# A change to a kernel

A Trainium2 kernel in raw Bass. Each change is traced through the code before it is run; then its result is given, and at the end why.

## The inputs

From the reference program:

~~~python
D_MODEL = 1024
BATCH = 1
SEQ = 1024
DEPTH = 1
ATTN_HEADS = 8
ATTN_HEAD_DIM = 64
ATTN_V_DIM = 2 * ATTN_HEAD_DIM
ATTN_WIDTH = ATTN_HEADS * 2 * ATTN_HEAD_DIM
Q_BLOCK = 128
CONV_WIDTH = 512
CONV_K = 3
POOL_WINDOWS = (2, 4, 8, 16)
POOL_GROUP = 128
POOL_WIDTH = POOL_GROUP * len(POOL_WINDOWS)
N_BRANCH = 3
D_FF = -(-8 * D_MODEL // (3 * 256)) * 256
EPS = 1e-6
OFF_Q = 0
OFF_K = OFF_Q + ATTN_WIDTH
OFF_V = OFF_K + ATTN_WIDTH
OFF_CB = OFF_V + ATTN_WIDTH
OFF_CC = OFF_CB + CONV_WIDTH
OFF_CH = OFF_CC + CONV_WIDTH
OFF_POOL = OFF_CH + CONV_WIDTH
OFF_GATE = OFF_POOL + POOL_WIDTH
IN_COLS = OFF_GATE + N_BRANCH * D_MODEL
kernel_name = "hybrid_diffattn_conv_pool_gated"
_drawn_inputs = setup_inputs
def setup_inputs(seed: int = 0) -> dict:
    key = jax.random.key(seed)
    ks = jax.random.split(key, 24)
    f32 = jnp.float32
    nrm = lambda k, shape, fan_in: jax.random.normal(k, shape, f32) * fan_in ** -0.5
    gain = lambda k, shape: 1.0 + 0.02 * jax.random.normal(k, shape, f32)
    L, D = DEPTH, D_MODEL
    return {
        "x": jax.random.normal(ks[0], (BATCH, SEQ, D), f32),
        "g_pre_mix": gain(ks[1], (L, D)),
        "w_in": nrm(ks[2], (L, D, IN_COLS), D),
        "b_gate": 0.02 * jax.random.normal(ks[3], (L, N_BRANCH * D), f32),
        "lambda_q1": 0.1 * jax.random.normal(ks[4], (L, ATTN_HEAD_DIM), f32),
        "lambda_k1": 0.1 * jax.random.normal(ks[5], (L, ATTN_HEAD_DIM), f32),
        "lambda_q2": 0.1 * jax.random.normal(ks[6], (L, ATTN_HEAD_DIM), f32),
        "lambda_k2": 0.1 * jax.random.normal(ks[7], (L, ATTN_HEAD_DIM), f32),
        "subln_g": gain(ks[8], (L, ATTN_V_DIM)),
        "w_attn_proj": nrm(ks[9], (L, ATTN_WIDTH, D), ATTN_WIDTH),
        "conv_w": nrm(ks[10], (L, CONV_K, CONV_WIDTH), CONV_K),
        "w_conv_proj": nrm(ks[11], (L, CONV_WIDTH, D), CONV_WIDTH),
        "pool_w": nrm(ks[12], (L, len(POOL_WINDOWS), POOL_GROUP, POOL_GROUP), POOL_GROUP),
        "pool_scale": 1.0 + 0.1 * jax.random.normal(ks[13], (L, POOL_WIDTH), f32),
        "w_pool_proj": nrm(ks[14], (L, POOL_WIDTH, D), POOL_WIDTH),
        "w_out": nrm(ks[15], (L, D, D), D),
        "g_post_mix": gain(ks[16], (L, D)),
        "g_pre_ffn": gain(ks[17], (L, D)),
        "w_gate_up": nrm(ks[18], (L, D, 2 * D_FF), D),
        "w_down": nrm(ks[19], (L, D_FF, D), D_FF),
        "g_post_ffn": gain(ks[20], (L, D)),
    }
def setup_inputs(seed=0):
    import zlib
    import numpy as np
    out = dict(_drawn_inputs(seed))
    spreads = {}
    factors = {'b_gate': 8.0,
     'lambda_k1': 4.161,
     'lambda_q2': 4.429,
     'subln_g': 6.254,
     'g_post_mix': 3.472,
     'g_pre_ffn': 3.462,
     'g_post_ffn': 18.538,
     'pool_scale': 2.692}
    for name, (base, spread) in spreads.items():
        noise = np.random.default_rng([zlib.crc32(name.encode()), seed]).standard_normal(out[name].shape)
        drawn = base * np.exp(spread * noise) if base else spread * noise
        out[name] = __import__('jax').numpy.asarray(drawn.astype(out[name].dtype))
    for name, factor in factors.items():
        out[name] = (out[name] * factor).astype(out[name].dtype)
    return out
~~~

## The kernel

This version passes the check below. Parts that the changes do not touch are left out, as marked.

~~~python
import math
from contextlib import ExitStack, contextmanager
import concourse.bass as bass
from concourse import mybir
F32 = mybir.dt.float32
F32R = mybir.dt.float32r
ALU = mybir.AluOpType
ACT = mybir.ActivationFunctionType
AX_X = mybir.AxisListType.X
P = 128
HALF = 512
EPS = 1e-6
# ... lines 13 to 32 left out
    before = {c: c.first for c in advance}
# ... lines 34 to 47 left out
def build(nc, x, g_pre_mix, w_in, b_gate, lambda_q1, lambda_k1, lambda_q2, lambda_k2, subln_g,
          w_attn_proj, conv_w, w_conv_proj, pool_w, pool_scale, w_pool_proj, w_out, g_post_mix,
          g_pre_ffn, w_gate_up, w_down, g_post_ffn, out):
    _, S, D = x.shape
# ... lines 52 to 56 left out
    KT = D // P
# ... lines 58 to 62 left out
    assert S == D == 2 * HALF and KT == TT == HEADS == 8 and HV == P and CT == len(WINDOWS) == 4 and FC == 11
    OFF_Q, OFF_K, OFF_V = 0, D, 2 * D
    OFF_CB = 3 * D
# ... lines 66 to 74 left out
    with ctx:
# ... lines 76 to 81 left out
        RF = R2 + 65536
# ... lines 83 to 96 left out
        w_o = at("w_o", [P, 2, KT, D], F32R, R2)
# ... lines 98 to 107 left out
        ff_sum = at("ff_sum", [P, TT, D], F32, R2 + 32768)
        w_v = at("w_v", [P, 2, KT, D], F32R, R2)
# ... lines 110 to 134 left out
        x_tile = at("x_tile", [P, 2, D], F32, RF)
        xs_tile = at("xs_tile", [P, 2, D], F32, RF + 8192)
        g_pre_mix_b = at("g_pre_mix_b", [P, D], F32, RF + 16384)
# ... lines 138 to 163 left out
        g_post_mix_b = at("g_post_mix_b", [P, D], F32, RM)
        g_pre_ffn_b = at("g_pre_ffn_b", [P, D], F32, RM + 4096)
        x1 = at("x1", [P, 2, D], F32, RM + 8192)
        row = at("row", [P, D], F32, RT)
        silu = at("silu", [P, S], F32, RM)
        hf_raw = at("hf_raw", [P, S], F32, RM + 4096)
        g_post_ffn_b = at("g_post_ffn_b", [P, D], F32, RM)
# ... lines 171 to 173 left out
        junk_ff = at("junk_ff", [P, D], F32, RM + 4096)
        ident = const("ident", [P, P])
        mask = const("mask", [P, 2, P])
# ... lines 177 to 184 left out
        rstd = const("rstd", [P, 2, 4])
# ... lines 186 to 197 left out
        ps = ctx.enter_context(nc.psum_tensor("ps", [P, 8, 512], F32))
# ... lines 199 to 206 left out
        v_dram = nc.dram_tensor("v_scratch", (2, S, D), F32).ap()
        y_dram = nc.dram_tensor("y_scratch", (HEADS, P, 2 * S), F32).ap()
        x1_dram = nc.dram_tensor("x1_scratch", (S, D), F32).ap()
        gate_dram = nc.dram_tensor("gate_scratch", (3 * D, S), F32).ap()
# ... lines 211 to 224 left out
        g1_landed, g2_landed, g3_landed = sem("g1_landed"), sem("g2_landed"), sem("g3_landed")
# ... lines 226 to 228 left out
        squared, rstd_ready, rows_ready = sem("squared"), sem("rstd_ready"), sem("rows_ready")
# ... lines 230 to 296 left out
        XQ = [("G", OFF_GATE + 6 * P, 6 * P)]
        for j in (0, 2):
            XQ += [("C", OFF_CC + j * P, j * P), ("H", OFF_CH + j * P, j * P), ("B", OFF_CB + j * P, j * P)]
        for j in (0, 2):
            XQ += [("U", OFF_POOL + j * P, j * P), ("G", OFF_GATE + D + j * P, D + j * P)]
        XQ += [("G", OFF_GATE + D + j * P, D + j * P) for j in (4, 6, 8, 10)]
# ... lines 303 to 309 left out
        def quads_of(kinds, q):
            return sum(kind in kinds for kind, _, _ in XQ[:q])
        def part_of(buf, c, half, pad=0):
# ... lines 313 to 325 left out
        S_ROW = {name: j for j, (name, _) in enumerate(DOWN)}
# ... lines 327 to 338 left out
                     ("B11", 2): (8, 11, grid[:, HH, 0:3, 0]), ("B21", 0): (0, 4, grid[:, LL, 0:4, 0]),
                     ("B21", 1): (4, 8, grid[:, HH, 4:8, 0]), ("B21", 2): (8, 11, grid[:, LL, 4:7, 0]),
                     ("B12", 0): (0, 4, grid[:, HH, 4:8, 1]), ("B12", 1): (4, 8, grid[:, LL, 4:8, 1]),
                     ("B12", 2): (8, 11, rf_pieces[:, 2:5]), ("B22", 0): (0, 4, rf_pieces[:, 5:9]),
                     ("B22", 1): (4, 7, rf_pieces[:, 9:12]), ("B22", 2): (7, 11, raw_pieces[:, 0:4])}
        def wd_wait(eng, name, c):
            eng.wait_ge(*wd_landed[name, [j for j in range(3) if c < WD_GROUPS[name, j][1]][0]])
        T_SUMS = [(14 + c, "T1", c) for c in range(FC)] + [(19 + c, "T2", c) for c in range(FC)]
        T_SUMS = sorted(T_SUMS, key=lambda made: made[0])
        T_SUMS += [(33 + c, "T3", c) for c in range(FC)] + [(44 + c, "T4", c) for c in range(FC)]
        T_NTH = {(name, c): j + 1 for j, (_, name, c) in enumerate(T_SUMS)}
        def s_piece(g):
            return rf_pieces[:, (12 + g % 6) % 16]
        def x1_tile(i):
            if i < 4:
                return grid[:, i // 2, 4 + 2 * (i % 2):6 + 2 * (i % 2), 1]
            return ring_pieces[:, 2 * (i - 4):2 * (i - 4) + 2]
        def v_part(m):
            return slice(2 * (m % 4), 2 * (m % 4) + 2), slice(HALF * (m // 4), HALF * (m // 4) + HALF)
        def first_tile(m):
            return raw_first[:, m, :] if m < 4 else raw[:, m - 4, :] if m < 6 else raw_last[:, m - 6, :]
        def wait_evacuated(eng, g, plus=0):
            eng.wait_ge(evacuated[g.slot(4, plus)], g.rounds(4, plus + 4))
        block = ctx.enter_context(nc.Block())
        @block.sync
        def _(sp):
            n = Count()
            def load(src, cols=P):
                slot = n.slot(2)
                wait_apart(sp, sp_passed, w_lo, n.at(-1))
                dst = raw[:, slot, :]
                if cols:
                    dst = dst.rearrange("p (k c) -> p k c", c=cols)[:, 0:src.shape[1], :]
                sp.dma_start(dst, src).then_inc(raw_landed[slot], 16)
                n.next()
            def tile_of(w, first, cols=P):
                return w[0].rearrange("(k p) c -> p k c", p=P)[:, :, bass.ds(first, cols)]
            def v_tile(m):
# ... lines 377 to 387 stand in the diff
                load(tile_of(w_in, OFF_K + P * h))
                load(tile_of(w_in, OFF_Q + P * h))
            with turns(sp, (HEADS - 2) // 2, {n: 4}) as it:
                for j in range(2):
                    load(tile_of(w_in, it * (2 * P) + (OFF_K + P * (2 + j))))
                    load(tile_of(w_in, it * (2 * P) + (OFF_Q + P * (2 + j))))
            for j in range(6):
                load(tile_of(w_in, OFF_GATE + P * j))
            for q, (kind, col, _) in enumerate(XQ):
                if q < 2:
                    for b in range(2):
                        sp.wait_ge(v_landed[b], 32 * HEADS // 2)
                    sp.wait_ge(tr_free[0], TT + HEADS * TT)
                    sp.wait_ge(tr_free[1], TT + HEADS * (TT + TT // 2))
                else:
                    sp.wait_ge(xt_lo, 7 * (q - 1))
                sp.dma_start(x_pair[q % 2][:, :, :], tile_of(w_in, col, 2 * P)).then_inc(x_pair_landed[q % 2], 16)
            sp.wait_ge(x_products, made(NQ - 1, "P1"))
            for j in range(4, 8):
                load(tile_of(w_in, OFF_GATE + 2 * D + P * j))
            for m in range(KT):
                load(tile_of(w_attn_proj, P * m))
                if m == 1:
                    load(pool_w[0].rearrange("g c d -> c g d"))
                if m == 5:
                    for b in range(4):
                        sp.wait_ge(conv_stored[b], 16 * 2)
                if m >= 5:
                    load(conv_dram[P * (m - 5):P * (m - 4), :], 0)
            load(tile_of(w_conv_proj, 0, 2 * P), 2 * P)
            load(conv_dram[P * 3:P * 4, :], 0)
            for j in range(KT):
                if j < 3:
                    load(tile_of(w_conv_proj, 2 * P * (j + 1), 2 * P), 2 * P)
                elif j < KT - 1:
                    load(tile_of(w_pool_proj, 2 * P * (j - 3), 2 * P), 2 * P)
                load(tile_of(w_out, P * j))
            load(tile_of(w_gate_up, 0))
# ... lines 426 to 441 left out
            def load_wd(name, j):
                c0, c1, dst = WD_GROUPS[name, j]
                rows = w_down[0].rearrange("(c f p) d -> f p c d", f=2, p=P)[int(name[1]) - 1]
                cols = slice(HALF * (int(name[2]) - 1), HALF * int(name[2]))
# ... lines 446 to 477 left out
            load_wd("B21", 1)
            load_wd("B21", 2)
            sp.wait_ge(products_done, LAST_QUAD + 6)
            load_s(6)
            load_s(7)
            load_wd("B12", 0)
            load_s(8)
            load_wd("B12", 1)
            load_s(9)
            load_wd("B12", 2)
            load_s(10)
            load_wd("B22", 0)
            load_s(11)
            sp.wait_ge(products_done, 7 * QUADS)
            load_wd("B22", 1)
            load_s(12)
            sp.wait_ge(t_lo, 7 * QUADS)
            load_wd("B22", 2)
            for g in range(13, STEPS):
                load_s(g)
            for i in range(TT - 1):
                sp.wait_ge(out_ready, i + 1)
                sp.dma_start(out[0, P * i:P * (i + 1), :], ff_sum[:, i, :]).then_inc(out_stored, 16)
            for half in range(2):
                sp.wait_ge(out_ready, TT + half)
                sp.dma_start(out[0, P * (TT - 1):, HALF * half:HALF * (half + 1)],
                             ff_sum[:, TT - 1, HALF * half:HALF * (half + 1)]).then_inc(out_stored, 16)
            sp.wait_ge(out_stored, 16 * (TT + 2))
        @block.gpsimd
        def _(pool):
            x_h = x[0]
            step, g = Count(), Count()
            def did(ins):
                ins.then_inc(pool_step, 1)
                step.next()
                pool.wait_ge(pool_step, step.at())
            def rstd_of(b, kind):
                pool.wait_ge(half_ready, 1)
                did(pool.tensor_scalar(rstd[:, b, kind:kind + 1], ssq[:, b, kind:kind + 1], 1.0 / D, EPS,
# ... lines 517 to 522 stand in the diff
            pool.memset(minus_half[:, :], -0.5).then_inc(half_ready, 1)
            def store_v(i):
                for half in range(2):
                    wait_evacuated(pool, g)
                    for a in range(2):
                        pool.dma_start(v_dram[a, P * i:P * (i + 1), HALF * half:HALF * (half + 1)],
                                       v_out[:, a, half, :].bitcast(F32)).then_inc(v_stored[2 * a + half], 16)
                    g.next()
            for i in range(TT):
                pool.wait_ge(squared, i + 1)
                if i >= 2:
                    pool.wait_ge(rows_ready, i)
                rstd_of(i % 2, 0)
                for j in (2, 3) if i == 1 else range(max(i + 2, 4), min(i + 3, TT)):
                    pool.wait_ge(rows_ready, j)
                    pool.dma_start(x_tile[:, j % 2, :], x_h[P * j:P * (j + 1), :]).then_inc(x_landed[j % 2], 16)
                if i == 1:
                    for n, lam in enumerate((lambda_q1, lambda_k1, lambda_q2, lambda_k2)):
                        pool.dma_start(lam_in[:, n, :], lam[0, :].partition_broadcast(P)).then_inc(lam_landed, 16)
                    pool.dma_start(g_sub[:, :], subln_g[0, :].partition_broadcast(P)).then_inc(lam_landed, 16)
                if i >= 2:
                    store_v(i - 2)
            for t0 in range(16):
                pool.memset(over_t[:, t0:t0 + 1], 1.0 / (t0 + 1)).then_inc(over_ready, 1)
            pool.wait_ge(over_ready, 16)
            for c in range(2):
                did(pool.memset(mask[:, c, :], 0.0))
                pool.affine_select(out=mask[:, c, :], in_=mask[:, c, :], compare_op=ALU.is_ge, fill=MASKED,
                                   base=0, pattern=[[-1, P]], channel_multiplier=1).then_inc(mask_ready, 1)
                pool.wait_ge(mask_ready, c + 1)
            store_v(TT - 2)
            store_v(TT - 1)
            def load_v(par, h):
                for a in range(2):
                    pool.dma_start(vh[:, par, a].bitcast(F32),
                                   v_dram[a].rearrange("(t p) c -> p t c", p=P)[:, :, bass.ds(h * HV, HV)])\
                        .then_inc(v_landed[par], 16)
            for b in range(4):
                pool.wait_ge(v_stored[b], 16 * TT)
# ... lines 562 to 571 left out
            def norm(i):
# ... lines 573 to 575 left out
                did(pool.tensor_scalar(o_scale[:, b:b + 1], o_ssq[:, b:b + 1], 1.0 / HV, EPS, ALU.mult, ALU.add))
                did(pool.tensor_tensor(o_scale[:, b:b + 1], o_scale[:, b:b + 1], minus_half[:, :], ALU.pow))
                pool.tensor_tensor(o_scale[:, b:b + 1], o_scale[:, b:b + 1], rsums[:, i % 4, 0:1], ALU.mult)\
# ... lines 579 to 621 left out
            for q, (kind, _, row0) in enumerate(XQ):
# ... lines 623 to 654 left out
            for j in range(4):
# ... lines 656 to 658 left out
                pool.dma_start(gate_dram[2 * D + P * (4 + j):2 * D + P * (5 + j), :], stage[:, j % 2, :])\
# ... lines 660 to 683 left out
            pool.dma_start(g_post_mix_b[:, :], g_post_mix[0, :].partition_broadcast(P)).then_inc(g2_landed, 16)
            gate_used(17)
            pool.dma_start(g_pre_ffn_b[:, :], g_pre_ffn[0, :].partition_broadcast(P)).then_inc(g2_landed, 16)
# ... lines 687 to 741 left out
            pool.dma_start(g_post_ffn_b[:, :], g_post_ffn[0, :].partition_broadcast(P)).then_inc(g3_landed, 16)
# ... lines 743 to 755 left out
            for i in range(4):
                pool.wait_ge(squared, 2 * TT + 4 + i + 1)
                pool.tensor_scalar(tail_sq[:, i:i + 1], tail_sq[:, i:i + 1], 1.0, D * EPS, ALU.mult, ALU.add)\
                    .then_inc(rstd_ready, 1)
            for i in range(4):
                pool.wait_ge(squared, 2 * TT + 8 + i + 1)
                pool.wait_ge(out_ready, 4 + i - 1)
                pool.wait_ge(rstd_ready, 3 * TT + 8)
                did(pool.tensor_tensor(rstd[:, i % 2, 3:4], ssq[:, i % 2, 3:4], tail_sq[:, i:i + 1], ALU.add))
                pool.tensor_tensor(rstd[:, i % 2, 3:4], rstd[:, i % 2, 3:4], minus_half[:, :], ALU.pow)\
                    .then_inc(rstd_ready, 1)
        @block.scalar
        def _(act):
            n, r, g, p = Count(), Count(), Count(), Count()
            tr = [Count(), Count()]
            junk = ps[:, 6:8, :].rearrange("p a b -> p (a b)")
            def copy(dst, src, **kw):
                return act.activation(dst, src, ACT.Copy, **kw)
            def split(dst, elems=1024, cols=0, free=None):
                slot = n.slot(2)
                act.wait_ge(raw_landed[slot], n.rounds(2, 2 - KT) * 16)
                if free:
                    wait_for(act, *free)
                src = raw[:, slot, 0:elems]
                copy(dst, src.rearrange("p (k c) -> p k c", c=cols) if cols else src).then_inc(w_hi, 1)
                n.next()
            def split_ring(free):
                split(ring[:, r.slot(2), HH, :], free=free)
                r.next()
            def split_next():
                split_ring((groups_done, g.at()))
            def transposed_hi(b, dst, blocks=4):
                wait_apart(act, act_passed, tr_done[b], tr[b].at(1))
                copy(dst, ps[:, TB[b], 0:P * blocks].rearrange("p (k t) -> p k t", t=P)).then_inc(tr_hi, 1)
                tr[b].next()
            def square_x(i):
                if i < 2:
                    act.wait_ge(x_first[i], 16)
                else:
                    act.wait_ge(x_landed[i % 2], 16 * (i // 2))
                wait_for(act, rstd_ready, i - 1)
                wait_for(act, squared, i)
                act.activation(junk, x_tile[:, i % 2, :], ACT.Square, accum_out=ssq[:, i % 2, 0:1])\
                    .then_inc(squared, 1)
# ... lines 800 to 815 stand in the diff
                    x_hi(i + 1)
                if i + 2 < TT:
                    square_x(i + 2)
                if i in (3, 5):
                    split_ring((w_lo, KT))
                if i == 3:
                    act.wait_ge(lam_dots, 2)
                    act.activation(lam_exp[:, :], lam_dot[:, :], ACT.Exp).then_inc(lam_exps, 1)
                for half in range(2):
                    act.wait_ge(groups_done, g.at(1))
                    for a in range(2):
                        wait_for(act, v_stored[2 * a + half], 16 * i)
                    copy(v_out[:, HH, half, :], ps[:, g.slot(4), :]).then_inc(v_high, 1)
                    g.next()
            t, heads_out = Count(), Count()
            def proj_hi_of(par, which, half, first=False):
                act.wait_ge(proj_done, p.at(1))
                copy((kt, qt)[which][:, par, HH, HALF * half:HALF * (half + 1)], ps[:, proj_bank(first, half), :],
                     scale=(1.0, HD ** -0.5)[which]).then_inc(proj_hi, 1)
                p.next()
            def raw_gates(which, half):
                act.wait_ge(proj_done, p.at(1))
                copy(gates_raw[:, which, HALF * half:HALF * (half + 1)], ps[:, PROJ_BANK, :]).then_inc(proj_lo, 1)
                p.next()
            def first_gates():
                act.wait_ge(diff_ready, HEADS * TT)
                act.wait_ge(small_landed, 16 * 5)
                act.wait_ge(proj_lo, p.at())
                for m in range(2):
                    act.activation(merged[:, m, :], gates_raw[:, m, :], ACT.Sigmoid, bias=bias_g[:, m:m + 1])\
                        .then_inc(gates_first, 1)
            def sigmoid_half(dst, bias_col):
                wait_apart(act, act_passed, groups_done, g.at(1))
                act.activation(dst, ps[:, g.slot(4), :], ACT.Sigmoid, bias=bias_col)\
                    .then_inc(evacuated[g.slot(4)], 1)
                g.next()
            def sigmoid(dst, bias_col):
                for half in range(2):
# ... lines 854 to 865 left out
            def take_u_lo(i):
                act.wait_ge(pv_done, t.at(-1))
                wait_for(act, u_ready, t.at(-2))
                copy(u_lo[:, :], ps[:, U_BANK, HV:2 * HV]).then_inc(u_lo_ready, 1)
# ... lines 870 to 943 left out
            def x_hi_of(name, q, summed=False):
# ... lines 945 to 950 left out
                copy(x_op[name][:, HH], src).then_inc(xt_hi, 1)
            def x_s_hi(kept):
                copy(s_op[kept][:, HH], s_raw[kept][:, LL]).then_inc(xs_hi, 1)
            def x_copy(dst, bank):
                copy(dst[:, :], ps[:, bank, :]).then_inc(x_copied, 1)
# ... lines 956 to 959 left out
            def direct_part(q):
                kind, _, row0 = XQ[q]
# ... lines 962 to 972 left out
                else:
                    done = copy(part, src)
# ... lines 975 to 1049 left out
            def pool_out(c):
                for half in range(2):
                    act.wait_ge(groups_done, g.at(1))
                    copy(yp[:, HH, c, HALF * half:HALF * (half + 1)], ps[:, g.slot(4), :],
                         scale=scale_p[:, c:c + 1]).then_inc(yp_hi, 1)
                    g.next()
            for m in range(KT):
# ... lines 1057 to 1059 left out
                if m < 4:
                    act.wait_ge(d_ready, 2 * m + 2)
                    copy(yp[:, HH, m, :], d_raw[:, :]).then_inc(d_hi, 1)
# ... lines 1063 to 1073 left out
            def merged_hi(i, newer=0):
                wait_apart(act, act_passed, groups_done, g.at(-newer))
                copy(ring[:, r.slot(2), HH, :].rearrange("p (k t) -> p k t", t=P),
# ... lines 1077 to 1081 left out
            def residual(b, i, first=False, last=False):
# ... lines 1083 to 1085 left out
                bank = g.slot(4)
                wait_for(act, x1_squared, tile.at())
                act.activation(junk, ps[:, bank:bank + 2, :].rearrange("p a b -> p (a b)"), ACT.Square,
# ... lines 1089 to 1115 left out
            def t_hi_of(name, b, summed=False):
# ... lines 1117 to 1122 left out
                copy(t_op[name][:, HH], src).then_inc(t_hi, 1)
            def bank_copy(dst, bank):
                copy(dst[:, :], ps[:, bank, :]).then_inc(copied, 1)
# ... lines 1126 to 1173 left out
            def op_hi_of(g):
# ... lines 1175 to 1178 left out
                copy(d_op[:, g % 4, 0, :], s_piece(g)).then_inc(op_hi, 1)
# ... lines 1180 to 1183 left out
                copy(d_op[:, g % 4, 2, :], wd_piece(t_name, c)).then_inc(op_hi, 1)
            def down_copy(product, tile0, col):
                for i in range(4):
                    act.wait_ge(down_done, 4 * FC * product + 4 * (FC - 1) + i + 1)
                    copy(ff_sum[:, tile0 + i, HALF * col:HALF * (col + 1)], ps[:, DOWN_BANKS[product][i], :])\
# ... lines 1189 to 1194 left out
            def s_hi_of(kept):
                copy(s_op[kept][:, HH], s_raw[kept][:, LL]).then_inc(s_hi, 1)
# ... lines 1197 to 1230 left out
            for g in range(4, STEPS):
# ... lines 1232 to 1248 left out
                if 6 * FC + 4 <= g < 6 * FC + 8:
                    i = g - 6 * FC - 4
                    act.wait_ge(down_added, 4 + i + 1)
                    act.wait_ge(squared, 2 * TT + 4 + i)
                    act.activation(junk_ff[:, 0:HALF], ff_sum[:, 4 + i, HALF:D], ACT.Square,
                                   accum_out=tail_sq[:, i:i + 1]).then_inc(squared, 1)
            for i in range(4):
                act.wait_ge(down_added, 8 + i + 1)
                act.wait_ge(rstd_ready, 3 * TT + 8 + i - 1)
                act.wait_ge(squared, 2 * TT + 8 + i)
                act.activation(junk_ff[:, 0:HALF], ff_sum[:, 4 + i, 0:HALF], ACT.Square,
                               accum_out=ssq[:, i % 2, 3:4]).then_inc(squared, 1)
        @block.vector
        def _(dve):
            n, r, g, p = Count(), Count(), Count(), Count()
            tr = [Count(), Count()]
            trs, step = Count(), Count()
            def did(ins):
                ins.then_inc(dve_step, 1)
                step.next()
                dve.wait_ge(dve_step, step.at())
            def lo(dst, src, hi):
                return dve.tensor_tensor(dst, src, hi.bitcast(F32), ALU.subtract)
            def split(buf, elems=1024, cols=0):
                slot = n.slot(2)
                dve.wait_ge(w_hi, n.at(1))
                src = raw[:, slot, 0:elems]
                lo(buf(LL), src.rearrange("p (k c) -> p k c", c=cols) if cols else src, buf(HH)).then_inc(w_lo, 1)
                n.next()
            def split_next():
                slot = r.slot(2)
                split(lambda s: ring[:, slot, s, :])
                r.next()
            def transposed_lo(b, buf, blocks=4):
                dve.wait_ge(tr_hi, trs.at(1))
                lo(buf(LL), ps[:, TB[b], 0:P * blocks].rearrange("p (k t) -> p k t", t=P), buf(HH))\
                    .then_inc(tr_free[b], 1)
                trs.next()
# ... lines 1287 to 1310 stand in the diff
                    x_lo(i + 1)
                if i + 2 < TT:
                    x_rows(i + 2)
                if i in (3, 5):
                    split_next()
                if i == 2:
                    dve.wait_ge(lam_landed, 16 * 5)
                    for j in range(2):
                        did(dve.tensor_tensor(lam_in[:, 2 * j, :], lam_in[:, 2 * j, :], lam_in[:, 2 * j + 1, :],
                                              ALU.mult))
                        dve.tensor_reduce(lam_dot[:, j:j + 1], lam_in[:, 2 * j, :], AX_X, ALU.add)\
                            .then_inc(lam_dots, 1)
                if i == 4:
                    dve.wait_ge(lam_exps, 1)
                    did(dve.tensor_tensor(neg_lam[:, :], lam_exp[:, 1:2], lam_exp[:, 0:1], ALU.subtract))
                    did(dve.tensor_scalar(neg_lam[:, :], neg_lam[:, :], -LAMBDA_INIT, None, ALU.add))
                    did(dve.tensor_scalar(g_sub[:, :], g_sub[:, :], 1.0 - LAMBDA_INIT, None, ALU.mult))
                for half in range(2):
                    dve.wait_ge(v_high, 2 * i + half + 1)
                    for b in range(2):
                        wait_for(dve, v_stored[2 * b + half], 16 * i)
                    lo(v_out[:, LL, half, :], ps[:, g.slot(4), :], v_out[:, HH, half, :])\
                        .then_inc(evacuated[g.slot(4)], 1)
                    g.next()
            t = Count()
            def proj_lo_of(par, which, half, first=False):
                dve.wait_ge(proj_hi, p.at(1))
                buf, s = (kt, qt)[which], slice(HALF * half, HALF * (half + 1))
                dve.scalar_tensor_tensor(buf[:, par, LL, s], ps[:, proj_bank(first, half), :], (1.0, HD ** -0.5)[which],
                                         buf[:, par, HH, s].bitcast(F32), ALU.mult, ALU.subtract)\
                    .then_inc(proj_lo, 1)
                p.next()
            def difference(i, ahead=None):
                w, s, b = P * (i + 1), i % 4, i % 2
                dve.wait_ge(exp_done, t.at(1) * 2)
                did(dve.reciprocal(rsums[:, s, :], sums[:, s, :]))
                did(dve.tensor_scalar(d_scale[:, b:b + 1], sums[:, s, 0:1], rsums[:, s, 1:2], neg_lam[:, :],
                                      ALU.mult, ALU.mult))
                if ahead:
                    ahead()
                dve.scalar_tensor_tensor(diff[:, b, 0:w], e_t[:, b, 1, 0:w], d_scale[:, b:b + 1],
                                         e_t[:, b, 0, 0:w], ALU.mult, ALU.add).then_inc(diff_ready, 1)
            def masked(i):
                dve.wait_ge(scores_done, t.at(1))
                block = ps[:, i // 4:i // 4 + 3:2, P * (i % 4):P * (i % 4 + 1)]
                did(dve.tensor_tensor(block, block, mask[:, :, :], ALU.add))
# ... lines 1357 to 1360 left out
            def y_of(i):
                dve.wait_ge(o_scaled, t.at(-2))
                dve.scalar_tensor_tensor(y_row[:, i % 2, :], u_row[:, i % 2, :],
                                         o_scale[:, i % 2:i % 2 + 1], g_sub[:, :], ALU.mult, ALU.mult)\
# ... lines 1365 to 1422 left out
            def whole(dst, a, kh, half):
                s = slice(HALF * half, HALF * (half + 1))
                did(dve.tensor_tensor(dst, a[:, HH, 4 * kh:4 * kh + 4, s].bitcast(F32),
# ... lines 1426 to 1459 left out
            def x_combine(q, turn, c, half, bank, kept, n_copy):
# ... lines 1461 to 1470 left out
                dve.tensor_tensor(part, ps[:, bank, :], kept[:, :], ALU.add).then_inc(x_combined, 1)
                if kind in "HB":
                    dve.wait_ge(x_combined, 3 * q + turn)
                    done = dve.tensor_tensor(part, part, part_of(stage, c, half), ALU.mult)
                    if kind == "B":
                        done.then_inc(conv_ready, 1)
                    else:
                        did(done)
            def direct_product(q):
# ... lines 1480 to 1486 left out
                dve.tensor_tensor(part_of(conv_in, 1, 0, 2), ps[:, BANKS[q % 2][0], :], part_of(stage, 1, 0), ALU.mult)\
                    .then_inc(direct_dve, 1)
            def convolve(q, c):
                dve.wait_ge(direct_dve, quads_of("HB", q + c))
                col = XQ[q][2] // P + c
                did(dve.tensor_scalar(stage[:, c, :], conv_in[:, c, 0:S], conv_k[:, 0, col:col + 1], None, ALU.mult))
                for k in (1, 2):
                    did(dve.scalar_tensor_tensor(stage[:, c, :], conv_in[:, c, k:k + S], conv_k[:, k, col:col + 1],
                                                 stage[:, c, :], ALU.mult, ALU.add))
# ... lines 1496 to 1564 left out
            def pool_d(c):
# ... lines 1566 to 1569 left out
                for dst in (sum_a, sum_b, sum_a, sum_b)[:c + 1]:
                    did(dve.tensor_tensor(dst[:, 16:16 + S], src[:, 16:16 + S], src[:, 16 - k:16 + S - k], ALU.add))
# ... lines 1572 to 1574 left out
                did(dve.tensor_tensor(first_w[:, 0:w], src[:, 16:16 + w], over_t[:, 0:w], ALU.mult))
                dve.scalar_tensor_tensor(d_raw[:, w:S], src[:, 16 + w:16 + S], 1.0 / w, u_pad[:, c, 16 + w:16 + S],
                                         ALU.mult, ALU.subtract).then_inc(d_ready, 1)
                dve.tensor_tensor(d_raw[:, 0:w], first_w[:, 0:w], u_pad[:, c, 16:16 + w], ALU.subtract)\
                    .then_inc(d_ready, 1)
            def pool_out(c):
                for half in range(2):
                    dve.wait_ge(yp_hi, 2 * c + half + 1)
                    s = slice(HALF * half, HALF * (half + 1))
                    dve.scalar_tensor_tensor(yp[:, LL, c, s], ps[:, g.slot(4), :], scale_p[:, c:c + 1],
                                             yp[:, HH, c, s].bitcast(F32), ALU.mult, ALU.subtract)\
# ... lines 1586 to 1590 left out
            for m in range(KT):
# ... lines 1592 to 1599 left out
                for half in range(2):
                    dve.wait_ge(groups_done, g.at(1))
                    s = slice(HALF * half, HALF * (half + 1))
                    dve.tensor_tensor(merged[:, m, s], gate[:, s], ps[:, g.slot(4), :], ALU.mult)\
# ... lines 1604 to 1616 left out
            for j in range(KT):
# ... lines 1618 to 1620 left out
                for turn, (m1, half) in enumerate(order):
# ... lines 1622 to 1626 left out
                    m, s = 2 * (j % 4) + m1, slice(HALF * half, HALF * (half + 1))
                    gate = gate_of(KT + 2 * j + m1)
                    dve.wait_ge(groups_done, g.at(1))
                    dve.tensor_tensor(gated[:, turn % 2, :], gate[:, s], ps[:, g.slot(4), :], ALU.mult)\
# ... lines 1631 to 1640 left out
            def residual(b, i, first=False, last=False):
# ... lines 1642 to 1646 left out
                for half in range(2):
                    s = slice(HALF * half, HALF * (half + 1))
                    dve.scalar_tensor_tensor(row[:, s], ps[:, g.slot(4), :], rstd[:, b, 1:2], g_post_mix_b[:, s],
                                             ALU.mult, ALU.mult).then_inc(evacuated[g.slot(4)], 1)
# ... lines 1651 to 1661 left out
                dve.scalar_tensor_tensor(row[:, :], x1[:, b, :], rstd[:, b, 2:3], g_pre_ffn_b[:, :],
                                         ALU.mult, ALU.mult).then_inc(hn_rows, 1)
# ... lines 1664 to 1675 left out
            def hidden(half, newer):
                wait_evacuated(dve, g, -newer)
                dve.wait_ge(groups_done, g.at(1))
                s = slice(HALF * half, HALF * (half + 1))
                dve.tensor_tensor(hf_raw[:, s], silu[:, s], ps[:, g.slot(4), :], ALU.mult)\
# ... lines 1681 to 1698 left out
            def combine(kind, c, half, bank, kept, n_copy, n_combined):
                dve.wait_ge(copied, quad.at() * 3 + n_copy)
                if kind == 0:
                    dve.wait_ge(s_stored[("S3", "S1", "S2")[n_combined - 1]], chunk.at() * 16 + 16)
                    dve.tensor_tensor(gated_part(c, half), ps[:, bank, :], kept[:, :], ALU.add).then_inc(combined, 1)
                    return
                wait_for(dve, hidden_ready, chunk.at() * 4 + (n_combined - 1))
                dve.tensor_tensor(up_sum[:, :], ps[:, bank, :], kept[:, :], ALU.add).then_inc(combined, 1)
# ... lines 1707 to 1710 left out
                dve.tensor_tensor(hidden_part(c, half), up_sum[:, :], gated_part(c, half), ALU.mult)\
                    .then_inc(hidden_ready, 1)
            def last_up(product):
# ... lines 1714 to 1716 left out
                dve.tensor_tensor(hidden_part(1, 0), ps[:, BANKS[1][0], :], gated_part(1, 0), ALU.mult)\
# ... lines 1718 to 1777 left out
            def first_sums():
                a11, a21, a12, a22 = (grid[:, HH, j, 1] for j in range(4))
                dve.wait_ge(first_again[0], 48)
                did(dve.tensor_tensor(a22, a21, a22, ALU.add))
                did(dve.tensor_tensor(a21, a11, a21, ALU.subtract))
                did(dve.tensor_tensor(a11, a22, a11, ALU.subtract))
                did(dve.tensor_tensor(a12, a12, a11, ALU.subtract))
# ... lines 1785 to 1859 left out
            def finish(i):
                b = i % 2
                dve.wait_ge(rstd_ready, 3 * TT + i + 1)
                did(dve.scalar_tensor_tensor(ff_sum[:, i, :], ff_sum[:, i, :], rstd[:, b, 3:4], g_post_ffn_b[:, :],
                                             ALU.mult, ALU.mult))
                row_i = ff_sum[:, i, :].rearrange("p (a c) -> p a c", a=2)
                dve.tensor_tensor(row_i, x1_tile(i), row_i, ALU.add).then_inc(out_ready, 1)
            def weighted(i, half, n_squared):
                dve.wait_ge(squared, n_squared)
                f = ff_sum[:, 4 + i, HALF * half:HALF * (half + 1)]
                did(dve.scalar_tensor_tensor(f, f, math.sqrt(D), g_post_ffn_b[:, HALF * half:HALF * (half + 1)],
                                             ALU.mult, ALU.mult))
            def last_rows(i, parts=(0, 2)):
                dve.wait_ge(rstd_ready, 3 * TT + 8 + i + 1)
                for a, b in zip(parts, parts[1:]):
                    row_i = ff_sum[:, 4 + i, :].rearrange("p (a c) -> p a c", a=2)[:, a:b, :]
                    dve.scalar_tensor_tensor(row_i, row_i, rstd[:, i % 2, 3:4], x1_tile(4 + i)[:, a:b, :],
                                             ALU.mult, ALU.add).then_inc(out_ready, 1)
# ... lines 1878 to 1908 left out
        def _(pe):
# ... lines 1910 to 1912 left out
                pe.wait_ge(w_lo, n.at(1))
                n.next()
            def group(operands, weights=None, midway=None, middle=None):
                bank = g.slot(4)
                if g.first >= 4:
                    wait_evacuated(pe, g, -4)
                pairs = list(operands)
                for i, (lhs, rhs) in enumerate(pairs):
                    if midway and i == (middle or len(pairs) // 2):
                        midway()
                    if weights is not None and i % (2 * len(PASSES)) == 0:
                        pe.wait_ge(w_lo, weights + i // (2 * len(PASSES)) + 1)
                    last = pe.matmul(ps[:, bank, :], lhs, rhs, start=i == 0, stop=i == len(pairs) - 1)
                last.then_inc(groups_done, 1)
                g.next()
            def transpose_rows(b, src, blocks=4):
                wait_for(pe, tr_free[b], tr[b].at())
                for k in range(blocks):
                    last = pe.transpose(ps[:, TB[b], P * k:P * (k + 1)], src[:, P * k:P * (k + 1)], ident[:, :])
                last.then_inc(tr_done[b], 1)
                tr[b].next()
            def job(moving, cols=P, blocks=KT, order=None):
                job_weights()
                slot = r.slot(2)
                w = ring[:, slot].rearrange("p s (k c) -> p s k c", c=cols)
                for m, half in order or [(m, half) for m in range(cols // P) for half in range(2)]:
                    group((w[:, a, k, P * m:P * (m + 1)], moving[:, b, k, HALF * half:HALF * (half + 1)])
                          for k in range(blocks) for a, b in PASSES)
                r.next()
            def half_job(moving, half):
                if half == 0:
                    job_weights()
                slot = r.slot(2)
                group((ring[:, slot, a, P * k:P * (k + 1)], moving[:, b, k, HALF * half:HALF * (half + 1)])
                      for k in range(KT) for a, b in PASSES)
                if half == 1:
                    r.next()
            def x_transposed(i):
# ... lines 1951 to 1958 stand in the diff
                    pe.wait_ge(tr_free[1], i + 1)
                for half in range(2):
                    midway, middle = None, None
# ... lines 1962 to 1968 stand in the diff
            n.next(KT)
            t = Count()
            heads_v = Count()
            def proj_part(which, part, par, first=False, piece=(0, 4)):
                half, k0 = part // 2, 4 * (part % 2)
                if part == 0 and piece[0] == 0:
                    job_weights()
                if part % 2 == 0 and piece[0] == 0:
                    wait_for(pe, proj_lo, p.at(-1 if first else 0))
                for k in range(k0 + piece[0], k0 + piece[1]):
                    for a, b in PASSES:
                        last = pe.matmul(ps[:, proj_bank(first, half), :], proj_weights(which, par, a)[:, P * k:P * (k + 1)],
                                         xn[:, b, k, HALF * half:HALF * (half + 1)],
                                         start=(k == 0 and (a, b) == PASSES[0]),
                                         stop=(k == KT - 1 and (a, b) == PASSES[-1]))
                if part % 2 == 1:
                    last.then_inc(proj_done, 1)
                    p.next()
            def scores(par, i):
                wait_for(pe, exp_done, t.at() * 2)
                for chunk in range(i // 4 + 1):
                    w = min(HALF, P * (i + 1) - HALF * chunk)
                    for n_pass, (a, b) in enumerate(PASSES):
                        for c in range(2):
                            rows = slice(HD * c, HD * (c + 1))
                            last = pe.matmul(ps[:, 2 * c + chunk, 0:w], qt[rows, par, a, P * i:P * (i + 1)],
                                             kt[rows, par, b, HALF * chunk:HALF * chunk + w],
                                             start=n_pass == 0, stop=n_pass == 2)
                last.then_inc(scores_done, 1)
            def diff_transposed(i):
                pe.wait_ge(diff_ready, t.at())
                for b in range(i // 4 + 1):
                    blocks = min(4, i + 1 - 4 * b)
                    transpose_rows(b, diff[:, i % 2, HALF * b:HALF * b + P * blocks], blocks)
            def weighted_values(par, i, newer):
                if i == 0:
                    pe.wait_ge(v_landed[par], heads_v.rounds(2, 2) * 32)
                    heads_v.next()
# ... lines 2007 to 2068 left out
            def x_product(bank, name, block, opens=False):
                for k in range(4):
                    for a, b in PASSES:
                        last = pe.matmul(ps[:, bank, :], x_op[name][:, a, k, :], block(b, k),
# ... lines 2073 to 2104 left out
            for _ in range(2):
# ... lines 2106 to 2118 left out
            for _ in range(3):
# ... lines 2120 to 2159 left out
            def gate_or_up(up, half, midway=None):
                if half == 0:
                    job_weights()
                group(((ring[:, r.slot(2, up), a, P * k:P * (k + 1)], hn[:, b, k, HALF * half:HALF * (half + 1)])
                       for k in range(KT) for a, b in PASSES), midway=midway)
            gate_or_up(0, 0)
            gate_or_up(1, 0, midway=hn_transposed)
# ... lines 2167 to 2171 left out
            for _ in range(2):
# ... lines 2173 to 2178 left out
            def product(bank, name, block, opens=False):
                for k in range(4):
                    for a, b in PASSES:
                        last = pe.matmul(ps[:, bank, :], t_op[name][:, a, k, :], block(b, k),
# ... lines 2183 to 2259 left out
_INS = ["x", "g_pre_mix", "w_in", "b_gate", "lambda_q1", "lambda_k1", "lambda_q2", "lambda_k2", "subln_g",
# ... lines 2261 to 2278 left out
~~~

## The check

Each version is built for the chip and then run in the instruction-level simulator with its race detector on. The run must end, and the outputs must be finite and agree with the reference within bounds. A version can fail by a data race, a semaphore race, a deadlock, NaN or inf, wrong values, a read of memory that it has not written, or a refusal by the build. The simulator fills memory that was never written with NaN and refuses most reads of bytes that still belong to an earlier tile.

## Change 1, to the kernel above

~~~diff
--- before.py
+++ after.py
@@ -377,11 +377,10 @@
                 k, c = v_part(m)
                 return w_in[0, 0:D, OFF_V + c.start:OFF_V + c.stop].rearrange("(k p) c -> p k c", p=P)[:, k, :]
             sp.dma_start(x_tile[:, 0, :], x[0, 0:P, :]).then_inc(x_first[0], 16)
-            sp.dma_start(g_pre_mix_b[:, :], g_pre_mix[0, :].partition_broadcast(P)).then_inc(g1_landed, 16)
             for m in range(KT):
                 sp.dma_start(first_tile(m).rearrange("p (k c) -> p k c", c=HALF), v_tile(m))\
                     .then_inc(first_landed[m], 16)
-                if m == 5:
+                if m == 4:
                     sp.dma_start(x_tile[:, 1, :], x[0, P:2 * P, :]).then_inc(x_first[1], 16)
             n.next(KT)
             for h in range(2):
@@ -517,6 +516,7 @@
                                        ALU.mult, ALU.add))
                 pool.tensor_tensor(rstd[:, b, kind:kind + 1], rstd[:, b, kind:kind + 1], minus_half[:, :],
                                    ALU.pow).then_inc(rstd_ready, 1)
+            did(pool.memset(mask[0:1, 0, :], 1.0))
             did(pool.memset(ident[:, :], 0.0))
             pool.affine_select(out=ident[:, :], in_=ident[:, :], compare_op=ALU.not_equal, fill=1.0,
                                base=0, pattern=[[-1, P]], channel_multiplier=1).then_inc(ident_ready, 1)
@@ -800,16 +800,19 @@
             def x_hi(i, banks=range(2)):
                 for b in banks:
                     transposed_hi(b, xn[:, HH, 4 * b:4 * b + 4, P * i:P * (i + 1)])
+            act.dma_start(g_pre_mix_b[0:1, :], g_pre_mix[0:1, :]).then_inc(g1_landed, 16)
             square_x(0)
-            x_hi(0, [0])
             for m in range(KT):
                 k, c = v_part(m)
                 act.wait_ge(first_landed[m], 16)
                 copy(w_v[:, HH, k, c], first_tile(m).rearrange("p (k c) -> p k c", c=HALF)).then_inc(w_hi, 1)
                 n.next()
                 if m == 0:
-                    x_hi(0, [1])
-                if m == 5:
+                    act.wait_ge(g1_landed, 18)
+                    copy(g_pre_mix_b[:, :], ps[:, 2:4, :].rearrange("p a b -> p (a b)")).then_inc(g1_landed, 1)
+                if m < 2:
+                    x_hi(0, [m])
+                if m == 4:
                     square_x(1)
             for i in range(TT):
                 if i + 1 < TT:
@@ -1287,24 +1290,30 @@
             def x_rows(i):
                 dve.wait_ge(rstd_ready, i + 1)
                 wait_for(dve, tr_done[1], i - 1)
-                for c in (slice(0, HALF), slice(HALF, D)) if i == 0 else (slice(0, D),):
-                    dve.scalar_tensor_tensor(xs_tile[:, i % 2, c], x_tile[:, i % 2, c], rstd[:, i % 2, 0:1],
-                                             g_pre_mix_b[:, c], ALU.mult, ALU.mult).then_inc(rows_ready, 1)
+                if i == 0:
+                    for half in range(2):
+                        c = slice(HALF * half, HALF * (half + 1))
+                        dve.wait_ge(g1_landed, 17 + half)
+                        dve.scalar_tensor_tensor(xs_tile[:, 0, c], ps[:, 2 + half, :], rstd[:, 0, 0:1], x_tile[:, 0, c],
+                                                 ALU.mult, ALU.mult).then_inc(rows_ready, 1)
+                    return
+                if i == 1:
+                    dve.wait_ge(g1_landed, 19)
+                dve.scalar_tensor_tensor(xs_tile[:, i % 2, :], x_tile[:, i % 2, :], rstd[:, i % 2, 0:1],
+                                         g_pre_mix_b[:, :], ALU.mult, ALU.mult).then_inc(rows_ready, 1)
             def x_lo(i, banks=range(2)):
                 for b in banks:
                     transposed_lo(b, lambda s: xn[:, s, 4 * b:4 * b + 4, P * i:P * (i + 1)])
-            dve.wait_ge(g1_landed, 16)
             x_rows(0)
-            x_lo(0, [0])
             for m in range(KT):
                 k, c = v_part(m)
                 dve.wait_ge(w_hi, n.at(1))
                 lo(w_v[:, LL, k, c], first_tile(m).rearrange("p (k c) -> p k c", c=HALF), w_v[:, HH, k, c])\
                     .then_inc(w_lo, 1)
                 n.next()
-                if m == 0:
-                    x_lo(0, [1])
-                if m == 6:
+                if m < 2:
+                    x_lo(0, [m])
+                if m == 5:
                     x_rows(1)
             for i in range(TT):
                 if i + 1 < TT:
@@ -1951,8 +1960,18 @@
                 for b in range(2):
                     pe.wait_ge(rows_ready, b + 1 if i == 0 else i + 2)
                     transpose_rows(b, xs_tile[:, i % 2, HALF * b:HALF * (b + 1)])
+            def spare(bank, count):
+                for _ in range(count):
+                    pe.transpose(ps[:, bank, 0:P], ident[:, :], ident[:, :])
             pe.wait_ge(ident_ready, 1)
+            spare(0, 6)
+            pe.wait_ge(g1_landed, 16)
+            for half in range(2):
+                pe.matmul(ps[:, 2 + half, :], mask[0:1, 0, :], g_pre_mix_b[0:1, HALF * half:HALF * (half + 1)],
+                          start=True, stop=True).then_inc(g1_landed, 1)
+            spare(0, 6)
             x_transposed(0)
+            spare(0, 10)
             for i in range(TT):
                 pe.wait_ge(tr_free[0], i + 1)
                 if i:
@@ -1962,7 +1981,7 @@
                     if (i, half) == (0, 0):
                         midway = lambda: pe.wait_ge(tr_free[1], 1)
                     elif half == (i == 0) and i + 1 < TT:
-                        midway, middle = lambda: x_transposed(i + 1), 18 if i == 0 else None
+                        midway, middle = lambda: x_transposed(i + 1), None
                     group(((xn[:, a, k, P * i:P * (i + 1)], w_v[:, b, k, HALF * half:HALF * (half + 1)])
                            for k in range(KT) for a, b in PASSES), weights=4 * half if i == 0 else None, midway=midway,
                           middle=middle)
~~~

### Trace

1. The diff, hunk by hunk.
 - sp: the 128-partition load of `g_pre_mix_b` on `g1_landed` goes; the load of `x_tile[:, 1, :]` moves from m == 5 to m == 4.
 - pool: a memset of `mask[0:1, 0, :]` to 1.0 comes before `ident`.
 - act: a one-row DMA into `g_pre_mix_b[0:1, :]` (+16); a copy of banks 2 and 3 into `g_pre_mix_b` (+1); `x_hi(0, [m])` at m = 0, 1; `square_x(1)` at m == 4.
 - dve: `x_rows(0)` reads banks 2 and 3; new waits 17, 18 and 19 on `g1_landed`; `x_lo(0, [m])` at m = 0, 1; `x_rows(1)` at m == 5.
 - pe: `spare` transposes into bank 0; two one-row matmuls into banks 2 and 3 (+1 each).
 - pe: `middle` for i == 0 changes from 18 to None.

2. Can the sp move starve anything? `square_x(1)` waits for `x_first[1]` at 16. The DMA that raises it is issued after `first_tile(4)` and waits on nothing. No printed line touches slot 1 of `x_tile` earlier. Closed.

3. Who writes the ones row, and who overwrites it? `did(pool.memset(mask[0:1, 0, :], 1.0))` waits for its own completion before the `ident` work. PE passes `pe.wait_ge(ident_ready, 1)`, so the row is written before the matmul. The later `did(pool.memset(mask[:, c, :], 0.0))` comes after pool has waited on `rows_ready` in the TT loop. `rows_ready` is raised by `x_rows(0)` after `g1_landed` 17 and 18, both raised by the matmuls. The read and the overwrite are ordered.

4. Can the counts of `g1_landed` be met by the wrong increments?
 - The DMA gives 16. PE waits for 16, then gives 17 and 18.
 - act waits for 18, then gives 19.
 - dve waits for 17, 18 and 19.
 
 The full DMA count is reached before PE adds anything. The Trainium skill's TensorE page has matmuls completing in program order, so 17 means bank 2 and 18 means bank 3. Only act can supply 19. Closed.

5. Are the matmul operands legal? `lhsT = mask[0:1, 0, :]` is [1, 128] and `rhs` is [1, 512]. The output is [128, 512] fp32, exactly one bank, with start=True. Contraction over one row gives 1.0 × g on every partition. Row 0 of `g_pre_mix_b` is filled by the act DMA before 16. act rewrites that row only after 18, when both matmuls have read it. The dtype default of `const` is left out; `ident` and `mask` come from the same call, and `transpose_rows` already pairs `ident` with the F32 `xs_tile`. The dve instruction has one PSUM input and one SBUF tensor, and computes (g · rstd) · x, the old product regrouped. Closed.

6. Do the spare transposes harm bank 0? Six go before the row matmuls, six after them, and ten after `x_transposed(0)`. All are on PE, with `ident` in place. Group 0 then opens bank 0 with `start=i == 0`. No other engine reads bank 0 before `groups_done` 1. `x_transposed(0)` uses `TB`, whose values are left out. Closed for bank 0.

7. Can groups 2 and 3 overwrite banks 2 and 3 too early? `if g.first >= 4` gives the first four groups no evacuation wait, so another chain is needed. At i = 1 PE needs `tr_free[0]` at 2, raised by `x_lo(1)` on dve after `tr_hi`. That depends on `x_transposed(1)`, which waits for `rows_ready` 3. `x_rows(1)` raises it after `dve.wait_ge(g1_landed, 19)`, which is the completion of the act copy. `rows_ready` 1 and 2 cover the dve reads. Both readers are finished before group 2 writes.

8. Is there a deadlock at the start?
 - act issues the row DMA, squares x0 (`squared` 1), copies `first_tile(0)` (`w_hi` 1) and waits for 18.
 - PE reaches 18 from `ident_ready` and the DMA alone.
 - pool gives `rstd_ready` 1; dve gives `rows_ready` 1 and 2.
 - PE gives `tr_done[0]` and `tr_done[1]`.
 - act does `x_hi(0, [0])` at m = 0; dve, after `w_lo` 1, does `x_lo(0, [0])`.
 - m = 1 repeats this for bank b = 1, so `tr_free[1]` 1 follows `w_lo` 2.
 
 Group 0 needs `w_lo` 1 and 2, then `tr_free[1]` at its midpoint. No cycle.

9. Does the earlier `middle` block? The second group has 24 pairs, so the midpoint is 12. It has passed `w_lo` 5 and 6. `x_transposed(1)` needs `rows_ready` 3, raised by dve after m == 5, where `w_lo` is 6. That needs `rstd_ready` 2, from `square_x(1)` at act m == 4. `w_hi` 6 follows once act goes on to m = 5. dve does not need PE's second group. At the last trip, m = 7, no new wait exists. Closed.

10. Are the two readers of banks 2 and 3 kept apart? act runs `act.wait_ge(g1_landed, 18)` and then copies `ps[:, 2:4, :]` on all 128 partitions. dve runs `dve.wait_ge(g1_landed, 17 + half)` and reads `ps[:, 2 + half, :]`, also on all partitions. Could another wait order them?
 - act's preceding waits are `x_first[0]` and `first_landed[0]`; none is raised by `x_rows(0)`. The first wait that depends on `rows_ready` is inside `x_hi(0, [0])`, after the copy.
 - dve waits for `rstd_ready` 1, which follows `square_x(0)`. That orders dve after the square, not after the later copy. The wait for 19 is only in the i == 1 branch.
 
 So with `g1_landed` at 18, both may stream bank 2, and then bank 3, at once. The Trainium skill's PSUM page says two engines in one bank and quadrant collide even when both only read: the ScalarE-read with VectorE-read pair raised the error on every execute tried, and readers mostly got wrong data. It also calls for semaphores by bank and quadrant, not by address.

11. Does timing keep them apart? act's copy comes after a `first_tile(0)` copy of 1024 elements per partition, while dve waits for two pool steps on `rstd`. The two paths have similar length and depend on the arrival of two different DMAs. Nothing fixes the winner. Other printed pairs on one bank are chained: `lo(v_out...)` waits for `v_high`, and `transposed_lo` waits for `tr_hi`. This new pair has no such wait.

12. Weighing. Semaphore counts, deadlock, operand legality, first writes, values and the reuse of banks 2 and 3 all close. What remains is the unordered sharing of those banks by the act copy and dve's `x_rows(0)`. The bytes are only read, so the doubt is whether the detector counts a pair of reads; by the chip's rule it is a bank conflict. The forecast is a PSUM bank conflict at the start of the kernel, before any wrong value could be seen.

Verdict before the run: it fails with a data race (chance of passing: 42 in 100).

### Result

The version failed with a data race.

~~~text
PsumBankConflict: PSUM bank conflict (core 0): Activation READ(ps) and the earlier DVE READ(ps) both use PSUM bank 2, partitions 0-31, and nothing orders them: the earlier instruction is DVE instruction #1 and engine Activation is only synchronized with DVE instructions through #0.
Prior Instruction I-4249 : DVE TensorScalarPtr wait:S[g1_landed]>=17 out=[dt.float32@xs_tile_101_set:[[2048, 128], [1, 512]]] in=[dt.float32@ps_set+1024:[[4096, 128], [1, 512]], dt.float32@rstd_158_set:[[8, 128], [1, 1]], dt.float32@x_tile_100_set:[[2048, 128], [1, 512]]] op0=AluOpType.mult reverse0=False op1=AluOpType.mult reverse1=False apply_transpose=False is_tensor_scalar_addr=False is_scalar_tensor_tensor=True is_tensor_tensor_scan=False negate_second_output=False  update:S[rows_ready]++1
Current Instruction I-1727 : ACT Activation wait:S[g1_landed]>=18 out=[dt.float32@g_pre_mix_b_102_set:[[1024, 128], [1, 1024]]] in=[dt.float32@ps_set+1024:[[4096, 128], [1, 1024]], 0, 1, 0] func=ActivationFunctionType.Copy  update:S[g1_landed]++1
~~~

## Trying a fix

Step 10 found this pair. Activation's copy waits only for `g1_landed` 18; the DVE read waits for 17 and raises `rows_ready`. A wait for `rows_ready` 2 before the copy orders it after both reads, covering bank 3 as well as the reported bank 2.

~~~diff
--- before.py
+++ after.py
@@ -810,4 +810,5 @@
                 if m == 0:
                     act.wait_ge(g1_landed, 18)
+                    act.wait_ge(rows_ready, 2)
                     copy(g_pre_mix_b[:, :], ps[:, 2:4, :].rearrange("p a b -> p (a b)")).then_inc(g1_landed, 1)
                 if m < 2:
~~~

Both `x_rows(0)` instructions finish before the copy reads banks 2 and 3. They need `g1_landed` 18 and `rstd_ready` 1, whose `square_x(0)` act has already issued, so no cycle forms. `rows_ready` 3 follows the copy through `g1_landed` 19, so the wait cannot race with it. The remaining risk is a second fault hidden behind this one, in the left-out bank assignments or the one-row operands; it looks small. Chance of passing: 87 in 100.

The patched version passed the check.

The run confirms that the added wait removes the reported conflict, and the check found no other fault behind it; the patched version was not run on a chip. The patch cures the fault. It gives up any overlap of Activation's copy with the two DVE reads, and it also holds back Activation's later work. Making `x_rows(0)` wait for `g1_landed` 19 would order the pair the other way; no run tested that.

## Why change 1 failed

The rule is the one that the Trainium skill's PSUM page gives: two engines may not use one bank and quadrant at the same time, reads included. Two waits on the producer order neither reader against the other. Before the change a DMA filled `g_pre_mix_b` in SBUF on all 128 partitions, so neither engine read the gain from PSUM. A chip would be harmed when the reads overlap in time in one bank and quadrant: the page measured the error and wrong data.

The trace in hindsight. The forecast was right. Step 10 decided it, and its finding holds: no wait linked the DVE reads to the copy. The result settles the doubt of step 12: the checker does count a pair of reads. Step 11's "similar length" is an estimate that no run shows, and the finding did not need it. Step 6 leaned on `TB`, and step 5 on the dtype default of `const`, both left out; the patched version keeps those lines, and the check found nothing there.

To carry over. When a change lets two engines access one bank and quadrant of PSUM after the same producer, check that one access is ordered after the other's completion, directly or through a chain of waits; waits on the producer's semaphore alone order neither, and a pair of reads still conflicts.
